# A transformer stack with several attention forms, routed experts and feed-forward layers

A Trainium2 kernel in Tile, and a series of changes to it. Each change is traced through the code, then its result is given.

The kernel works on 256 tokens of width 1024 as two row tiles. Dense weights stream from `wd` through a ring of `raw` tiles; ScalarE rounds each part of a tile to a high part, VectorE or GpSimd forms the low remainder, and `mm3` accumulates three matmuls per product in PSUM. Expert weights stream from `wm` as 24 chunks for each of eight groups of four experts: `moe_load` fills slots that `moe_tile` gives out in a cycle over `mslot`, and `moe_chunk` hands the chunks out in load order. After group 0 a `tc.If` block calls `overflow` when an expert has more than `CAP` = 32 tokens. Semaphores and slots come from tracked reads and writes, a slot passing on once its tile's last reader is done, and `pe_order` fixes the TensorE order where it is used, as in `dense_sq`.

## The inputs

The reference program's inputs, by name, type and shape:

~~~text
x: float32 [1, 256, 1024]
mem: float32 [1, 256, 1024]
norm_mix_w: float32 [1, 1024]
w_in: float32 [1, 1024, 3072]
attn_q_norm_w: float32 [1, 64]
attn_k_norm_w: float32 [1, 64]
ret_decay_f: float32 [1, 4]
ret_decay_b: float32 [1, 4]
ret_gn_w: float32 [1, 512]
w_out: float32 [1, 1024, 1024]
norm_mem_w: float32 [1, 1024]
norm_memkv_w: float32 [1, 1024]
w_mq: float32 [1, 1024, 1024]
w_mkv: float32 [1, 1024, 2048]
mem_q_norm_w: float32 [1, 256]
mem_k_norm_w: float32 [1, 256]
w_mo: float32 [1, 1024, 1024]
norm_moe_w: float32 [1, 1024]
w_group: float32 [1, 1024, 4]
w_router: float32 [1, 4, 1024, 8]
w_exp_gate: float32 [1, 32, 1024, 512]
w_exp_up: float32 [1, 32, 1024, 512]
w_exp_down: float32 [1, 32, 512, 1024]
w_in_2: float32 [2, 1024, 2208]
win_sink_2: float32 [2, 4]
mla_q_norm_2: float32 [2, 256]
mla_w_uq_2: float32 [2, 256, 384]
mla_kv_norm_2: float32 [2, 128]
mla_w_ukv_2: float32 [2, 128, 512]
ax_q_norm_2: float32 [2, 64]
ax_k_norm_2: float32 [2, 64]
diff_lambda_2: float32 [2, 4, 32]
diff_subln_2: float32 [2, 64]
w_out_2: float32 [2, 1024, 1024]
ffn_w_gu_2: float32 [2, 2, 1024, 5632]
ffn_w_down_2: float32 [2, 2, 2816, 1024]
ln_g_2: float32 [2, 3, 1024]
ln_b_2: float32 [2, 3, 1024]
~~~

## The kernel

This version passes the check below. Parts that the changes do not touch are left out, as marked.

~~~python
import math
from contextlib import ExitStack
import numpy as np
import concourse.bass as bass
import concourse.tile as tile
from concourse import mybir
F32 = mybir.dt.float32
F32R = mybir.dt.float32r
I32 = mybir.dt.int32
AF = mybir.ActivationFunctionType
OP = mybir.AluOpType
AX = mybir.AxisListType
S, D = 256, 1024
NT, NK = S // 128, D // 128
BIG = 1.0e30
N_EXP, CAP = 32, 32
FF = 512
D_FF = 2816
NFT = D_FF // 128
ALPHA = 4.0 ** 0.25
CH = 2048
HALVES = slice(0, 64), slice(64, 128)
M_EARLY, M_MID, M_LATE = 7, 6, 1
MIXERS = "BCHaDdAmw"
OUT = [k for k in MIXERS if k in "adwm"]
NAT, TAIL, PLACE = 2, 3, 4
WARM = 18
def _nat(w):
    k, n = w.shape
    out = []
    for c in range(0, n, 512):
        g = w[:, c:c + 512].reshape(k // 128, 128, -1).transpose(1, 0, 2)
        for i in range(0, k // 128, 4):
            out.append(g[:, i:i + 4])
    return out
def _sq(w, halves=(0, 1)):
    n = _nat(w)
    return [n[2 * c + h] for h in halves for c in range(2)]
def _trans(w):
    n = w.shape[1]
    g = w.reshape(NK, 128, n // 128, 128).transpose(1, 2, 0, 3)
    return [g[:, i:i + 2] for i in range(0, n // 128, 2)]
def _flat(chunks):
    return np.concatenate([np.ascontiguousarray(c).reshape(-1) for c in chunks])
def _cols(*ranges):
    return np.concatenate([np.arange(a, b) for a, b in ranges])
A_Q, A_K, A_V = 0, 256, 384
B_Q, B_KV, B_R = 512, 768, 896
C_Q, C_K, C_V = 928, 1184, 1312
D_Q, D_K, D_V = 1440, 1696, 1952
# ... lines 51 to 91 left out
def _pack_ffn(gu, down):
    g = gu.reshape(NK, 128, 2, NFT, 128).transpose(3, 1, 2, 0, 4)
    d = down.reshape(NFT // 2, 2, 128, D).transpose(0, 2, 1, 3)
    return [d[i] if kind == "d" else g[i].transpose(0, 2, 1, 3) if i < NAT else g[i] for kind, i in _ffn_order()]
# ... lines 96 to 104 left out
    def tok(m):
        return np.asarray(m, f).reshape(2, 128, S).transpose(1, 0, 2)
# ... lines 107 to 112 left out
    def rope(pos, dim):
        inv = (f(10000.0) ** (-np.arange(0, dim, 2, dtype=f) / f(dim))).astype(f)
        ang = pos.astype(f)[:, None] * inv[None, :]
        cs, sn = np.cos(ang).astype(f), np.sin(ang).astype(f)
        return np.concatenate([cs, cs], 1), np.concatenate([-sn, sn], 1)
# ... lines 118 to 125 left out
_VEC = ["norm_mix_w", "attn_q_norm_w", "attn_k_norm_w", "ret_decay_f", "ret_decay_b", "ret_gn_w", "norm_mem_w",
# ... lines 127 to 148 left out
class Net:
    def __init__(s, ctx, tc, a, out):
# ... lines 151 to 156 left out
        pool = lambda n, b, **k: ctx.enter_context(tc.tile_pool(name=n, bufs=b, **k))
# ... lines 158 to 163 left out
        s.ident = s.const.tile([128, 128], F32, name="ident")
        s.mhalf = s.const.tile([128, 8], F32, name="mhalf")
        nc.vector.memset(s.mhalf, -0.5)
    def bank(s, tag, name="ps"):
        return s.psum.tile([128, 512], F32, name=name, tag=tag, bufs=2)
    def turn(s, tags):
        tags.append(tags.pop(0))
        return tags[-1]
    def banks(s):
        return [[s.bank(t) for _ in range(2)] for t in "ab"]
    def stat(s, n, name="st"):
        return s.st.tile([128, n], F32, name=name, tag=f"st{n}", bufs={1: 12, 2: 32}.get(n, 8))
    def bcast(s, pool, name, n, off=0, tag=None, bufs=None, after=None):
        t = pool.tile([128, n], F32, name="bc_" + name, tag=tag or "bc_" + name, bufs=bufs)
        v = s.a[name]
        i = s.nc.sync.dma_start(t, bass.AP(tensor=v.tensor, offset=v.offset + off, ap=[[0, 128], [1, n]]))
        if after:
            s.issue_after(i, after)
        return t
    def column(s, pool, name, n, off=0, rep=1):
        t = pool.tile([n * rep, 1], F32, name="col_" + name)
        v = s.a[name]
        for r in range(rep):
            s.nc.sync.dma_start(t[r * n:(r + 1) * n],
                                  bass.AP(tensor=v.tensor, offset=v.offset + off, ap=[[1, n], [1, 1]]))
        return t
    def raw(s, width=CH, cuts=1):
        if s.ahead:
            return s.ahead.pop(0)
        t = s.ring.tile([128, CH], F32, name="raw", tag="raw")
        w = s.a["wd"]
        n = width // cuts
        for i in range(cuts):
            s.last_dma = s.nc.sync.dma_start(t[:, i * n:i * n + n], bass.AP(
                tensor=w.tensor, offset=w.offset + s.pos + i * n, ap=[[width, 128], [1, n]]))
        s.pos += 128 * width
        return t
    def weight(s, width=CH, parts=2, pool=None, own=None, cuts=1):
        r = s.raw(width, cuts)
        n = width // parts
        out = []
        for i in range(parts):
            if own and own[i]:
                h, l = own[i]
            elif pool:
                h, l = (pool.tile([128, n], F32R, name="own", tag=f"own{i}{j}") for j in range(2))
            else:
                h = s.wsp.tile([128, CH // 2], F32R, name="wh", tag="wh")
                l = s.wsp.tile([128, CH // 2], F32R, name="wl", tag="wl")
            rc = r[:, i * n:i * n + n]
            s.nc.scalar.activation(h[:, :n], rc, AF.Copy)
            s.nw += 1
            after = s.on_pool.pop(0) if s.on_pool else False
            eng = s.nc.gpsimd if after is not False or (s.pool_mod and s.nw % s.pool_mod == 0) else s.nc.vector
            i = eng.tensor_tensor(l[:, :n], rc, h[:, :n].bitcast(F32), op=OP.subtract)
            if eng is s.nc.gpsimd:
                s.pool_lo = i
            if after:
                s.issue_after(i, after)
            out.append((h, l))
        return out
    def own(s, p, i):
        return [[p.tile([128, CH // 2], F32R, name="own", tag=f"own{j}{k}{i}") for k in range(2)] for j in range(2)]
    def issue_after(s, i, j):
        s.tc.add_manual_dep(i.ins, j.ins.name, mybir.DependencyInfo(
            mybir.DependencyClass.NoSync, mybir.DependencyReason.DATA), reason="issue order")
    def plan(s, spec):
        s.on_pool = [{"-": None, "0": s.pows[-2], "1": s.pows[-1], "d": False}[c] for c in spec]
    def pe_order(s):
        return s.tc.manual_schedule(engines={mybir.EngineType.PE})
    def mm3(s, out, lh, ll, rh, rl, start, stop):
        mm = s.nc.tensor.matmul
        mm(out, lhsT=lh, rhs=rh, start=start, stop=False)
        mm(out, lhsT=lh, rhs=rl, start=False, stop=False)
        mm(out, lhsT=ll, rhs=rh, start=False, stop=stop)
    def dense_nat(s, x, n, done, stagger=False):
        xh, xl = x
        tag = s.turn(s.dense_tags)
        ps = [s.bank(tag) for _ in range(NT)]
        w = {}
        def part(t, c):
            if c not in w:
                w[c] = s.weight(4 * n)
            for j in range(4):
                k = 4 * c + j
                wh, wl = w[c][j // 2]
                tk = slice(t * 128, t * 128 + 128)
                cs = slice(j % 2 * n, j % 2 * n + n)
                s.mm3(ps[t][:, :n], xh[:, k, tk], xl[:, k, tk], wh[:, cs], wl[:, cs], k == 0, k == NK - 1)
            if c:
                done(t, ps[t])
        if stagger:
            for t in range(NT):
                for c in range(2):
                    part(t, c)
        else:
            for c in range(2):
                for t in range(NT):
                    part(t, c)
    def dense_sq(s, x, done, halves=(0, 1), own=None, ahead=None):
        xh, xl = x
        ps = s.banks()
        def part(i, t, c, w):
            tk = slice(t * 128, t * 128 + 128)
            for j in range(4):
                k = 4 * halves[i] + j
                wh, wl = w[j // 2]
                cs = slice(j % 2 * 512, j % 2 * 512 + 512)
                s.mm3(ps[t][c], xh[:, k, tk], xl[:, k, tk], wh[:, cs], wl[:, cs], i + j == 0, i + j == 4)
        for c in range(2):
            w = s.weight()
            for t in range(NT):
                part(0, t, c, w)
        w = [s.weight(own=own[2:] if own else None), s.weight(own=own and own[:2])]
        if ahead:
            ahead()
        with s.pe_order():
            for t in range(NT):
                for c in range(2):
                    part(1, t, c, w[c])
        for t in range(NT):
            for c in range(2):
                done(t, c, ps[t][c])
    def dense_trans(s, x, n, done):
        xh, xl = x
        w = s.weight(n * 1024, n)
# ... lines 290 to 296 left out
    def xsplit(s):
        h = s.xsp.tile([128, NK, S], F32R, name="xh", tag="xh")
        l = s.xsp.tile([128, NK, S], F32R, name="xl", tag="xl")
        return h, l
    def split(s, h, l, src, scale=None):
        nc = s.nc
        if scale is None:
            nc.scalar.activation(h, src, AF.Copy)
            nc.vector.tensor_tensor(l, src, h.bitcast(F32), op=OP.subtract)
        else:
            nc.scalar.activation(h, src, AF.Copy, scale=scale)
            nc.vector.scalar_tensor_tensor(l, src, scale, h.bitcast(F32), op0=OP.mult, op1=OP.subtract)
    def transpose4(s, src, n=4, tag="tr"):
        ps = s.bank(tag)
        for b in range(n):
            s.nc.tensor.transpose(ps[:, b * 128:b * 128 + 128], src[:, b * 128:b * 128 + 128], s.ident)
        return ps
    def tsplit(s, x, t, src, k0=0, n=8, tag="tr"):
        for k in range(0, n, 4):
            m = min(4, n - k)
            ps = s.transpose4(src[:, k * 128:], m, tag)
            tk = slice(t * 128, t * 128 + 128)
            s.split(x[0][:, k0 + k:k0 + k + m, tk], x[1][:, k0 + k:k0 + k + m, tk],
                    ps[:, :m * 128].rearrange("p (b c) -> p b c", b=m))
    def rsqrt(s, v, n, scale, eps):
        r = s.stat(n, "rv")
        s.nc.vector.tensor_scalar(r, v, scale, eps, op0=OP.mult, op1=OP.add)
        q = s.stat(n, "rq")
        s.last_pow = s.nc.gpsimd.tensor_tensor(q, r, s.mhalf[:, :n], op=OP.pow)
        return q
    def head_rstd(s, scratch, ps, heads, hd, eps):
        n = heads * hd
        s.nc.scalar.activation(scratch[:, :n], ps[:, :n], AF.Square)
# ... lines 330 to 332 left out
    def softmax(s, pool, ps, bias=None, slope=(1.0, 1.0), sink=None, norm=True, bufs=4):
        nc = s.nc
        mn = s.stat(2, "mn")
        p = pool.tile([128, 512], F32, name="pr", tag="pr", bufs=bufs)
# ... lines 337 to 368 left out
    def ptrans(s, pool, probs):
        pt = pool.tile([128, 4, S], F32, name="pt", tag="pt", bufs=2)
# ... lines 371 to 373 left out
        return pt
    def pv(s, out, v, pt, i, first=True, last=True):
        for j in range(NT):
            s.nc.tensor.matmul(out, lhsT=v(j), rhs=pt[:, 2 * i + j], start=first and j == 0, stop=last and j == 1)
    def scores(s, q, k):
        ps = s.bank("mm")
        for i in range(2):
            s.mm3(ps[:, i * S:i * S + S], q(i, 0), q(i, 1), k(i, 0), k(i, 1), True, True)
        return ps
    def pool(s, ctx, name, bufs=1, side=None):
        return ctx.enter_context(s.tc.tile_pool(name=name, bufs=bufs, side=side, reuse_waits="tile"))
    def residual_out(s, x, o, ahead=None):
        w = s.xsp.tile([128, NK, S], F32R, name="xw", tag="xh").rearrange("p k n -> p (k n)")
        def done(t, c, ps):
            xc = x[t][:, c * 512:c * 512 + 512]
            s.nc.vector.tensor_tensor(xc, ps, xc, op=OP.add)
        s.dense_sq(o, done, own=[None, (w[:, :CH // 2], w[:, CH // 2:])], ahead=ahead)
    def rms(s, p, x, w, out=None):
        nc = s.nc
        z = p.tile([128, D], F32, name="rms", tag="rms", bufs=2)
        q = s.rms_scale(z, x)
        for c in range(2):
            cs = slice(c * 512, c * 512 + 512)
            nc.vector.scalar_tensor_tensor(z[:, cs], x[:, cs], q, w[:, cs], op0=OP.mult, op1=OP.mult)
            yield c, z
    def rms_operand(s, src, name):
        hs = s.xsplit()
        with ExitStack() as ctx:
            p = s.pool(ctx, "rms")
            wn = s.bcast(p, name, D)
            for t in range(NT):
                for c, z in s.rms(p, src(p, t), wn):
                    s.tsplit(hs, t, z[:, c * 512:], k0=4 * c, n=4)
        return hs
    def mixer1(s):
        x = [s.xp.tile([128, D], F32, name="x", tag=f"x{t}") for t in range(NT)]
        hs = s.xsplit()
        with ExitStack() as ctx:
            p = s.pool(ctx, "rms")
            warm = p.tile([128, 512], F32R, name="warm")
            s.nc.vector.memset(warm.bitcast(F32), 0.0)
            ps = s.bank("mm")
            for _ in range(WARM):
                s.nc.tensor.matmul(ps, lhsT=warm[:, :128], rhs=warm, start=True, stop=True)
            for c in range(2):
                cs = slice(c * 512, c * 512 + 512)
                s.nc.sync.dma_start(x[0][:, cs], s.a["x"][:128, cs])
            s.nc.sync.dma_start(s.ident, s.a["ident"])
            s.nc.sync.dma_start(x[1], s.a["x"][128:])
            wn = s.bcast(p, "norm_mix_w", D)
            s.ahead = [s.raw(cuts=2)]
            for t in range(NT):
                for c, z in s.rms(p, x[t], wn):
                    s.tsplit(hs, t, z[:, c * 512:], k0=4 * c, n=4)
        o = s.xsplit()
        with ExitStack() as ctx:
            r = s.retention_start(ctx)
            with ExitStack() as c2:
                s.dilated(c2, hs, o)
            s.lambdas(r["p"])
            s.dense_tags = ["a", "b"]
            s.retention_proj(hs, r)
            s.dense_tags = ["a", "b"]
            s.mem_kv()
            s.on_pool = [None, False] * 3
            s.retention(r, o)
        s.residual_out(x, o)
        return x
    def zeros(s, ap):
        s.nc.gpsimd.memset(ap.bitcast(F32), 0.0)
    def head_normed(s, p, ps, heads, hd, eps, bufs=1):
        n = heads * hd
        y = p.tile([128, 512], F32, name="qn", tag="qn", bufs=bufs)
        r = s.head_rstd(y, ps, heads, hd, eps)
        s.nc.vector.tensor_tensor(y[:, :n].rearrange("p (h d) -> p h d", h=heads),
                                  ps[:, :n].rearrange("p (h d) -> p h d", h=heads),
                                  r[:, :, None].to_broadcast([128, heads, hd]), op=OP.mult)
        return y
    def dilated(s, ctx, hs, o):
        nc, a = s.nc, s.a
        p = s.pool(ctx, "attn1")
        qk = p.tile([128, 1], F32, name="qk")
        kt, qt = s.pair(p, "kt", 4, S), s.pair(p, "qt", 4, S)
        va = p.tile([128, 2, 512], F32, name="va")
        def kdone(t, ps):
            tp = s.transpose4(s.head_normed(p, ps, 8, 64, 1e-6)).rearrange("p (b c) -> p b c", b=4)
            tk = slice(t * 128, t * 128 + 128)
            s.split(kt[0][:, :, tk], kt[1][:, :, tk], tp)
        def qdone(t, ps):
            tp = s.transpose4(s.head_normed(p, ps, 8, 64, 1e-6)).rearrange("p (b c) -> p b c", b=4)
            tk = slice(t * 128, t * 128 + 128)
            s.split(qt[0][:, :, tk], qt[1][:, :, tk], tp, scale=qk)
        s.dense_nat(hs, 512, kdone, stagger=True)
        qw, kw = s.column(p, "attn_q_norm_w", 64, rep=2), s.column(p, "attn_k_norm_w", 64, rep=2)
        nc.gpsimd.tensor_tensor(qk, qw, kw, op=OP.mult)
        nc.gpsimd.tensor_scalar(qk, qk, -0.125, None, op0=OP.mult)
        s.dense_nat(hs, 512, qdone)
        s.dense_nat(hs, 512, lambda t, ps: nc.scalar.activation(va[:, t], ps, AF.Copy))
        for g in range(2):
            po = s.bank("b")
            for e, r in enumerate(HALVES):
                bias = p.tile([128, 2, 2, S], F32, name="bias", tag="bias", bufs=2)
                nc.sync.dma_start(bias, a["bias1"][:, 4 * g + 2 * e:4 * g + 2 * e + 2])
                probs = []
                for t in range(NT):
                    tk = slice(t * 128, t * 128 + 128)
                    ps = s.scores(lambda i, j: qt[j][r, 2 * g + i, tk], lambda i, j: kt[j][r, 2 * g + i])
                    probs.append(s.softmax(p, ps, [bias[:, i, t] for i in range(2)], bufs=3))
                pt = s.ptrans(p, probs)
                for i in range(2):
                    h = 4 * g + 2 * i + e
                    s.pv(po[r, i * S:i * S + S], lambda j: va[:, j, h * 64:h * 64 + 64], pt, i, i == 0, i == 1)
            s.split(o[0][:, 2 * g:2 * g + 2], o[1][:, 2 * g:2 * g + 2], po.rearrange("p (i c) -> p i c", i=2))
    def retention_start(s, ctx):
        p = s.pool(ctx, "ret")
        r = {"p": p}
        r["rqp"] = [p.tile([128, 2, 2, S], F32R, name=f"rqp{i}") for i in range(2)]
        r["rk"] = [p.tile([128, 2, S], F32R, name=f"rk{i}") for i in range(2)]
        r["rv"] = [p.tile([128, 512], F32, name=f"rv{t}") for t in range(NT)]
        r["gate"] = [p.tile([128, 512], F32, name=f"rg{t}") for t in range(NT)]
        r["gnw"] = s.bcast(p, "ret_gn_w", 512)
        r["lg"] = s.log_decay(p)
        for i in range(2):
            s.zeros(r["rqp"][i][0:64, :, 1, :])
            s.zeros(r["rqp"][i][64:128, :, 0, :])
        return r
    def retention_proj(s, hs, r):
        nc = s.nc
        rqp, rk = r["rqp"], r["rk"]
        def rqdone(i, ps):
            for e in range(2):
                pp = slice(64 * e, 64 * e + 64)
                s.split(rqp[0][pp, i, e, :], rqp[1][pp, i, e, :], ps[pp], scale=0.125)
        def rgdone(t, ps):
            nc.scalar.activation(r["gate"][t], ps, AF.Silu)
            nc.gpsimd.tensor_tensor(r["gate"][t], r["gate"][t], r["gnw"], op=OP.mult)
        s.dense_trans(hs, 2, rqdone)
        s.dense_trans(hs, 2, lambda i, ps: s.split(rk[0][:, i], rk[1][:, i], ps))
        s.dense_nat(hs, 512, lambda t, ps: nc.scalar.activation(r["rv"][t], ps, AF.Copy))
        s.dense_nat(hs, 512, rgdone)
    def log_decay(s, p):
        nc = s.nc
        d = p.tile([128, 8], F32, name="decay")
# ... lines 517 to 519 left out
        na = p.tile([128, 8], F32, name="lsna")
        nc.vector.scalar_tensor_tensor(na, d, -1.0, d, op0=OP.mult, op1=OP.min)
        z = p.tile([128, 8], F32, name="lsz")
        nc.scalar.activation(z, na, AF.Exp)
        w = p.tile([128, 8], F32, name="lsw")
# ... lines 525 to 527 left out
        w2 = p.tile([128, 8], F32, name="lsw2")
        nc.vector.tensor_tensor(w2, w, w, op=OP.mult)
        acc = p.tile([128, 8], F32, name="lsacc")
# ... lines 531 to 535 left out
        lg = p.tile([128, 8], F32, name="lg")
# ... lines 537 to 539 left out
    def retention(s, r, o):
        nc, lg = s.nc, r["lg"]
        with ExitStack() as ctx:
            p = s.pool(ctx, "ret2")
            dist = p.tile([128, 2, 2, S], F32, name="dist")
            nc.sync.dma_start(dist, s.a["dist"])
            def normed(t, y):
                mv = s.st.tile([128, 4, 2], F32, name="gmv", tag="gmv", bufs=2)
# ... lines 548 to 551 left out
                n = p.tile([128, 512], F32, name="rn", tag="rn", bufs=2)
# ... lines 553 to 564 left out
            for t in range(NT):
                y = s.bank("tr")
                tk = slice(t * 128, t * 128 + 128)
                for g in range(2):
                    ps = s.bank("mm")
                    dc = p.tile([128, NT, 2, 128], F32, name="dec", tag="dec", bufs=2)
# ... lines 571 to 574 left out
                    for e in range(2):
                        h = 2 * g + e
                        tmp = p.tile([128, NT, 128], F32, name="dtmp", tag="dtmp", bufs=2)
# ... lines 578 to 581 left out
                    rs = p.tile([128, NT, 2, 128], F32, name="rsc", tag="rsc", bufs=2)
# ... lines 583 to 590 left out
    def mem_kv(s):
        nc = s.nc
        def load(pool, t):
            m = pool.tile([128, D], F32, name="memx", tag="memx", bufs=2)
            nc.sync.dma_start(m, s.a["mem"][t * 128:t * 128 + 128])
            return m
# ... lines 597 to 601 left out
        for c in range(2):
            def done(t, ps):
                cs = slice(c * 512, c * 512 + 512)
                nc.scalar.activation(s.mv[:, t, cs], ps, AF.Copy)
            s.dense_nat(ms, 512, done)
    def mem_normed(s, p, dst, c, t, ps, w):
        y = p.tile([128, 512], F32, name="mqn", tag="pr", bufs=4 if w is not None else 1)
# ... lines 609 to 616 left out
    def memory(s, x, c0, cm):
# ... lines 618 to 621 left out
        with ExitStack() as ctx:
            p = s.pool(ctx, "attn2")
            mq = [p.tile([128, NK, S], F32R, name=f"mq{i}") for i in range(2)]
# ... lines 625 to 656 left out
    def moe_consts(s):
        nc, p = s.nc, s.moec
        wr = p.tile([128, NK, 37], F32, name="wr")
# ... lines 660 to 662 left out
        tri = p.tile([128, 128], F32, name="tri")
        nc.sync.dma_start(tri, s.a["tri"])
        ones = p.tile([128, 128], F32R, name="ones")
        nc.vector.memset(ones.bitcast(F32), 1.0)
        trir = p.tile([128, 128], F32R, name="trir")
        nc.vector.tensor_copy(trir, tri)
        slots = p.tile([128, 128], F32, name="slots")
        nc.gpsimd.iota(slots, pattern=[[1, 128]], base=0, channel_multiplier=0, allow_small_or_imprecise_dtypes=True)
        first = p.tile([128, N_EXP], F32, name="first")
        nc.gpsimd.iota(first, pattern=[[CAP, N_EXP]], base=1, channel_multiplier=0,
                       allow_small_or_imprecise_dtypes=True)
        base = p.tile([128, N_EXP // 4], F32, name="base")
        nc.gpsimd.iota(base, pattern=[[128, N_EXP // 4]], base=1, channel_multiplier=0,
                       allow_small_or_imprecise_dtypes=True)
        s.mconst = wr, wn, trir, ones, slots, first, base
    def moe_load(s, n):
        w = s.a["wm"]
        for _ in range(min(n, 24 * (N_EXP // 4) - s.mpos)):
            t = s.moe_tile()
            n = CH // (2 if s.mpos == 24 * (N_EXP // 4) - 1 else 1)
            for i in range(0, CH, n):
                j = s.nc.sync.dma_start(t[:, i:i + n], bass.AP(
                    tensor=w.tensor, offset=w.offset + s.mpos * 128 * CH + i, ap=[[CH, 128], [1, n]]))
                s.mdma.append(j)
                if s.mpos == 14:
                    s.issue_after(j, s.mdma[9])
            s.mpos += 1
            s.mq.append(t)
    def moe_tile(s):
        pool, tag = s.mslot[s.mturn % len(s.mslot)]
        s.mturn += 1
        return pool.tile([128, CH], F32, name="mraw", tag=tag)
    def moe_chunk(s):
        if s.mfree and s.mtaken != 23:
            s.moe_load(s.mfree)
            s.mfree = 0
        s.mfree += 1
        s.mtaken += 1
        return s.mq.pop(0)
    def moe_slots(s, pool, tags):
        s.mslot += [(pool, tag) for tag in tags]
        s.moe_load(len(tags))
    def moe_early(s, ctx):
        s.mslot, s.mpos, s.mturn, s.mfree, s.mtaken, s.mq, s.mdma = [], 0, 0, 0, 0, [], []
        s.moe_slots(s.pool(ctx, "mring0", side="right"), [f"m{i}" for i in range(M_EARLY)])
        s.moe_slots(s.xsp, ["xl"])
    def moe_start(s, ctx, c3, x):
        nc = s.nc
        wr, wn = s.mconst[:2]
        p = s.moeh
        rt = s.pool(c3, "route", side="right")
        s.moe_slots(s.xsp, ["xh", "xl", "xh"])
        s.moe_slots(s.pool(ctx, "mring3"), [f"m{i}" for i in range(M_LATE)])
        q = s.pool(ctx, "moeg")
        xg = q.tile([128, NK, 128], F32, name="xg")
        ht = s.pool(c3, "routeT")
        hT = ht.tile([128, NK, S], F32, name="hT")
        lg = s.bank("mm")
        r = []
        for t in range(NT):
            tk = slice(t * 128, t * 128 + 128)
            for c in range(2):
                k = 4 * c
                ps = s.transpose4(x[t][:, k * 128:], tag="a" if t else "tr")
                dst = hT[:, k:k + 4, tk]
                src = ps.rearrange("p (b c) -> p b c", b=4)
                if c:
                    nc.scalar.activation(dst, src, AF.Copy)
                else:
                    nc.vector.tensor_copy(dst, src)
            for k in range(NK):
                nc.tensor.matmul(lg[:, t * 36:t * 36 + 36], lhsT=hT[:, k, tk], rhs=wr[:, k, :36],
                                 start=k == 0, stop=k == NK - 1)
            r.append(s.rms_scale(xg.rearrange("p k n -> p (k n)"), x[t]))
        route = s.route(p, rt, lg, r)
        acc = s.banks()
        z = rt.tile([128, 128], F32R, name="zero")
        nc.vector.memset(z.bitcast(F32), 0.0)
        for t in range(NT):
            for c in range(2):
                for i in range(4):
                    nc.tensor.matmul(acc[t][c][:, i * 128:i * 128 + 128], lhsT=z, rhs=z, start=i == 0, stop=False)
        s.xr = xg[:, 6:]
        for t in range(NT):
            nc.scalar.activation(s.xr[:, t], x[t][:, :128], AF.Copy, scale=r[t])
        s.moe_onehots(q, 0, route[0])
        gates, most, late = s.route_gates(p, rt, *route, after=s.last_onehot)
        return q, xg, r, gates, acc, most, late
    def moe(s, ctx, x, qg, xg, r, gates, acc, most, late):
        nc = s.nc
        with ExitStack() as c2:
            q = s.pool(c2, "moew")
            s.moe_slots(s.pool(ctx, "mring2", side="right"), ["m"])
            NG = N_EXP // 4
            for g in range(NG):
                s.moe_group(q, qg, g, NG, x, r, gates, acc, xg)
                if g == 0:
                    cnt = nc.values_load(most, min_val=0, max_val=S)
                    with s.tc.If(cnt > CAP, preferred_fallthrough_block=False):
                        s.overflow(x, r, acc, late)
                    s.mturn -= 2
            for c in range(2):
                for t in range(NT):
                    xc = x[t][:, c * 512:c * 512 + 512]
                    nc.vector.tensor_tensor(xc, acc[t][c], xc, op=OP.add)
    def moe_onehots(s, q, g, sg):
        nc = s.nc
        slots = s.mconst[4]
        s.G = q.tile([128, NT, 128], F32, name="G", tag="G")
        e = q.tile([128, NT, 128], F32, name="ge", tag="ge")
        for t in range(NT):
            a, b = (sg[:, i, t, g:g + 1] for i in range(2))
            nc.vector.tensor_scalar(e[:, t], slots, a, None, op0=OP.is_equal)
            s.last_onehot = nc.vector.scalar_tensor_tensor(s.G[:, t], slots, b, e[:, t], op0=OP.is_equal, op1=OP.add)
    def moe_gather(s, q, g, x, r, gates, xg, k0, n):
        nc = s.nc
        wn = s.mconst[1]
        if g and not k0:
            s.moe_onehots(q, g, gates[0])
        first = not g and not k0
# ... lines 783 to 792 left out
    def moe_group(s, q, qg, g, NG, x, r, gates, acc, xg):
# ... lines 794 to 796 left out
        Gw, e = (q.tile([128, NT, 128], F32, name=n, tag=n) for n in ("Gw", "gwe"))
# ... lines 798 to 815 left out
        f = q.tile([128, FF], F32, name="mf", tag="my", bufs=2)
# ... lines 817 to 819 left out
        fT = q.tile([128, 4, 128], F32, name="fT", tag="fT")
        nc.scalar.activation(fT, ps.rearrange("p (b c) -> p b c", b=4), AF.Copy)
        ps = s.bank("tr")
        for t in range(NT):
            nc.tensor.transpose(ps[:, t * 128:t * 128 + 128], Gw[:, t], s.ident)
        gT = q.tile([128, S], F32, name="gT", tag="gT")
        nc.vector.tensor_copy(gT, ps[:, :S])
        for c in range(2):
            ps = s.bank("tr")
            for b in range(4):
                w = s.moe_chunk()
                for e in range(4):
                    nc.tensor.matmul(ps[32 * e:32 * e + 32], lhsT=fT[:, b, 32 * e:32 * e + 32],
                                     rhs=w[:, e * 512:e * 512 + 512], start=b == 0, stop=b == 3,
                                     tile_position=(0, 32 * e))
            y = q.tile([128, 512], F32, name="my", tag="my", bufs=2)
            nc.scalar.activation(y, ps, AF.Copy)
            for t in range(NT):
                nc.tensor.matmul(acc[t][c], lhsT=gT[:, t * 128:t * 128 + 128], rhs=y,
                                 start=False, stop=g == NG - 1)
    def rms_scale(s, scratch, x):
        nc = s.nc
        ss, b = s.stat(2, "ss"), s.stat(1, "ssb")
        for c in range(2):
            cs = slice(c * 512, c * 512 + 512)
            nc.scalar.activation(scratch[:, cs], x[:, cs], AF.Square, accum_out=ss[:, c:c + 1])
            if c == 0:
                nc.vector.tensor_scalar(b, ss[:, 0:1], 1.0 / D, 1e-6, op0=OP.mult, op1=OP.add)
        return s.rsqrt(ss[:, 1:2], 1, 1.0 / D, b)
    def route(s, keep, p, lg, r):
        nc, v = s.nc, s.nc.vector
        _, _, tri, ones, slots, first_slot, base = s.mconst
        E, NG = N_EXP, 4
        EG = E // NG
        T = lambda name, *shape: p.tile([128, NT] + list(shape), F32, name=name)
        lt = lg[:, :72].rearrange("p (t c) -> p t c", t=NT)
        gl, l4 = lt[:, :, :NG], lt[:, :, NG:].rearrange("p t (g e) -> p t g e", g=NG)
        el = p.tile([128, NT, NG, EG], F32, name="el")
        both = keep.tile([128, 2, NT, E], F32, name="choices")
        def first(src, m, n, name, o=None):
            big = lambda ap: ap[:, :, None].to_broadcast([128, m, n])
            x = p.tile([128, m], F32, name=name + "m")
            x4 = x.rearrange("p (t g) -> p t g", t=NT) if len(src.shape) == 4 else x
            v.tensor_reduce(x4, src, axis=AX.X, op=OP.max)
            q = p.tile([128, m, n], F32, name=name + "q")
            if len(src.shape) == 4:
                v.tensor_tensor(q.rearrange("p (t g) e -> p t g e", t=NT), src,
                                x4[:, :, :, None].to_broadcast([128, NT, m // NT, n]), op=OP.is_equal)
            else:
                v.tensor_tensor(q, src, big(x), op=OP.is_equal)
            v.scalar_tensor_tensor(q, q, -64.0, slots[:, None, :n].to_broadcast([128, m, n]), op0=OP.mult, op1=OP.add)
            i = p.tile([128, m], F32, name=name + "i")
            v.tensor_reduce(i, q, axis=AX.X, op=OP.min)
            if o is None:
                o = p.tile([128, m, n], F32, name=name + "o")
            v.tensor_tensor(o, q, big(i), op=OP.is_equal)
            return x, o
        o1, o2 = (both[:, i].rearrange("p t (g e) -> p (t g) e", g=NG) for i in range(2))
        m1, _ = first(l4, NT * NG, EG, "t1", o1)
        gm, gs = first(gl, NT, NG, "grp")
        v.scalar_tensor_tensor(el, both[:, 0].rearrange("p t (g e) -> p t g e", g=NG), -BIG, l4,
                               op0=OP.mult, op1=OP.add)
        m2, _ = first(el.rearrange("p t g e -> p (t g) e"), NT * NG, EG, "t2", o2)
        sel = gs.rearrange("p t g -> p (t g)")[:, :, None].to_broadcast([128, NT * NG, EG])
        v.tensor_tensor(o1, o1, sel, op=OP.mult)
        v.tensor_tensor(o2, o2, sel, op=OP.mult)
        used = p.tile([128, NT, E], F32R, name="used")
        v.tensor_tensor(used, both[:, 0], both[:, 1], op=OP.add)
        mm = nc.tensor.matmul
        ps = s.bank("mm")
        mm(ps[:, :2 * E], lhsT=tri, rhs=used.rearrange("p t e -> p (t e)"), start=True, stop=False)
        mm(ps[:, E:2 * E], lhsT=ones, rhs=used[:, 0], start=False, stop=True)
        rank = ps[:, :2 * E]
        ps = s.bank("tr")
        for t in range(NT):
            mm(ps[:, :E], lhsT=ones, rhs=used[:, t], start=t == 0, stop=t == 1)
        choices = both.rearrange("p i t e -> p i (t e)")
        q = p.tile([128, 2, NT * E], F32, name="slotq")
        place = lambda n: p.tile([128, 2, NT], F32, name=n)
        f, k = place("slotf"), place("slotk")
        red = lambda o: v.tensor_reduce(o.rearrange("p i t -> p (i t)"), q.rearrange("p i (t e) -> p (i t) e", t=NT),
                                        axis=AX.X, op=OP.add)
        v.tensor_tensor(q.rearrange("p i (t e) -> p (i t) e", t=NT), both.rearrange("p i t e -> p (i t) e"),
                        first_slot[:, None, :].to_broadcast([128, 2 * NT, E]), op=OP.mult)
        red(f)
        q = p.tile([128, 2, NT * E], F32, name="slotr")
# ... lines 906 to 909 left out
        sg = keep.tile([128, 2, NT, N_EXP // 4], F32, name="sg")
# ... lines 911 to 914 left out
    def route_gates(s, keep, p, sg, gl, gm, gs, m1, m2, both, rank, load, r, after):
        nc = s.nc
        class Late:
            def __getattr__(self, op):
                def issue(*a, **k):
                    i = getattr(nc.vector, op)(*a, **k)
                    s.issue_after(i, after)
                    return i
                return issue
        v = Late()
        E, NG = N_EXP, 4
        T = lambda name, *shape: p.tile([128, NT] + list(shape), F32, name=name)
# ... lines 927 to 940 left out
        rk = keep.tile([128, 2 * E], F32, name="rank")
        v.tensor_copy(rk, rank)
        most = keep.tile([128, 1], F32, name="most")
        v.tensor_reduce(most, load, axis=AX.X, op=OP.max)
        mosti = keep.tile([128, 1], I32, name="mosti")
# ... lines 946 to 950 left out
        w1, w2 = (keep.tile([128, NT], F32, name=n) for n in ("w1", "w2"))
# ... lines 952 to 1007 left out
    def lambdas(s, p):
        nc = s.nc
        s.nlam = []
        for l in range(2):
            lp = s.bcast(p, "diff_lambda_2", 128, l * 128, tag="lp").rearrange("p (i j d) -> p i j d", i=2, j=2)
            lm = p.tile([128, 2, 32], F32, name="lm", tag="lm")
            nc.gpsimd.tensor_tensor(lm, lp[:, :, 0], lp[:, :, 1], op=OP.mult)
            ls = p.tile([128, 2], F32, name="ls", tag="ls")
            nc.vector.tensor_reduce(ls, lm, axis=AX.X, op=OP.add)
            nc.scalar.activation(ls, ls, AF.Exp)
            nlam = s.const.tile([128, 1], F32, name=f"nlam{l}")
            nc.vector.tensor_tensor(nlam, ls[:, 1:2], ls[:, 0:1], op=OP.subtract)
            nc.vector.tensor_scalar(nlam, nlam, -(0.8 - 0.6 * math.exp(-0.3 * l)), None, op0=OP.add)
            s.nlam.append(nlam)
# ... lines 1022 to 1040 left out
    def ln_state(s, p, x, li):
        g, b = s.norm_weights(p, li)
        xa = []
        for t in range(NT):
            xa.append(p.tile([128, D], F32, name=f"xa{t}"))
# ... lines 1046 to 1048 left out
        st = [s.st.tile([128, 2 + 2 * t, 6], F32, name="lnst", tag=f"lnst{t}", bufs=2) for t in range(NT)]
# ... lines 1050 to 1061 left out
    def norm_weights(s, p, li):
        a = s.last_dma if li == 0 else None
        return s.bcast(p, "ln_g_2", D, li * D, tag="lng", after=a), s.bcast(p, "ln_b_2", D, li * D, tag="lnb", after=a)
    def ffn(s, x, hs, li, last):
        nc = s.nc
        with ExitStack() as ctx:
            p = s.pool(ctx, "ffn")
            acc = s.banks()
            hf = {}
            def down(t, c, i, w, part=slice(0, 512)):
                tk = slice(t * 128, t * 128 + 128)
                cs = slice(c * 512 + part.start, c * 512 + part.stop)
# ... lines 1074 to 1077 left out
            def up(i):
# ... lines 1079 to 1086 left out
                sg = p.tile([128, S], F32, name="sg", tag="sg", bufs=2)
                nc.scalar.activation(sg, ps[:, :S], AF.Silu)
                nc.vector.tensor_tensor(sg, ps[:, S:], sg, op=OP.mult)
                hf[i] = [p.tile([128, S], F32R, name=f"hf{u}", tag=f"hf{u}", bufs=10) for u in range(2)]
                s.split(hf[i][0], hf[i][1], sg)
            def first():
                ps = [s.bank("mm") for _ in range(NT)]
                ws = [s.weight(cuts=1 if li else 2) for _ in range(NAT)]
                for i in range(NAT):
                    hf[i] = [p.tile([128, S], F32R, name=f"hf{u}", tag=f"hf{u}", bufs=10) for u in range(2)]
                for t in range(NT):
                    tk = slice(t * 128, t * 128 + 128)
                    for i, w in enumerate(ws):
                        for k in range(NK):
                            wh, wl = w[k // 4]
                            cs = slice(k % 4 * 256, k % 4 * 256 + 256)
                            s.mm3(ps[t][:, i * 256:i * 256 + 256], hs[0][:, k, tk], hs[1][:, k, tk],
                                  wh[:, cs], wl[:, cs], k == 0, k == NK - 1)
                    pv = ps[t].rearrange("p (i u f) -> p i u f", i=2, u=2)[:, :NAT]
                    sg = p.tile([128, S], F32, name="sg", tag="sg", bufs=2)
                    sv = sg.rearrange("p (i f) -> p i f", i=2)[:, :NAT]
                    nc.scalar.activation(sv, pv[:, :, 0], AF.Silu)
                    nc.vector.tensor_tensor(sv, pv[:, :, 1], sv, op=OP.mult)
                    tp = s.transpose4(sg, NAT)
                    for i in range(NAT):
                        s.split(hf[i][0][:, tk], hf[i][1][:, tk], tp[:, i * 128:i * 128 + 128])
# ... lines 1113 to 1142 left out
    def mixer2(s, x, hs, l):
        o = s.xsplit()
        s.pool_mod = 0
        with ExitStack() as ctx:
# ... lines 1147 to 1149 left out
            rope = q.tile([128, 2, NT, 96], F32, name="rope")
# ... lines 1151 to 1179 left out
    def pair(s, p, name, *shape):
        return [p.tile([128] + list(shape), F32R, name=f"{name}{i}") for i in range(2)]
    def mixer2_state(s, p, l):
# ... lines 1183 to 1186 left out
        for n in ("wv", "cv", "mv", "dv"):
            m[n] = p.tile([128, NT, 128 if n in ("wv", "cv") else 256], F32, name=n)
        for n in ("wq", "cq", "dq", "dk"):
            m[n] = s.pair(p, n, 2, S)
        for n in ("mq", "mk"):
            m[n] = [p.tile([96, 4, S], F32R, name=f"{n}{i}") for i in range(2)]
# ... lines 1193 to 1198 left out
        sub = p.tile([128, 4, 64], F32, name="sub")
# ... lines 1200 to 1209 left out
        def vdone(t, ps):
            nc.scalar.activation(m["wv"][:, t], ps[:, :128], AF.Copy)
            nc.scalar.activation(m["dv"][:, t], ps[:, 128:384], AF.Copy)
        s.dense_nat(hs, 384, vdone)
    def window_proj(s, m, hs):
        wq, wk = m["wq"], m["wk"]
        s.dense_trans(hs, 2, lambda i, ps: s.split(wq[0][:, i], wq[1][:, i], ps, scale=m["qscale"][:, i:i + 1]))
        s.dense_trans(hs, 1, lambda i, ps: s.split(wk[0], wk[1], ps))
    def rope_apply(s, q, x, n, h, cos, sin):
        nc = s.nc
        t2 = q.tile([128, n, h], F32, name="ropet", tag=f"ropet{n * h}")
# ... lines 1221 to 1229 left out
    def mla_proj(s, q, m, hs, l, rope):
# ... lines 1231 to 1235 left out
        def bdone(t, ps):
            y = q.tile([128, 384], F32, name="by", tag="by", bufs=2)
# ... lines 1238 to 1243 left out
            k = q.tile([128, 32], F32, name=f"kr{t}")
# ... lines 1245 to 1250 left out
    def mla_heads(s, q, m, rope):
# ... lines 1252 to 1254 left out
        for t in range(NT):
# ... lines 1256 to 1260 left out
            y = q.tile([128, 4, 96], F32, name="my", tag="my", bufs=2)
# ... lines 1262 to 1271 left out
            y = q.tile([128, 4, 96], F32, name="my", tag="my", bufs=2)
# ... lines 1273 to 1282 left out
    def axial_proj(s, q, m, hs, l, rope):
        nc = s.nc
        tab = {}
        for name in ("ax_q_norm_2", "ax_k_norm_2"):
# ... lines 1287 to 1289 left out
            ws = q.tile([128, 2, 2, 16], F32, name="ws_" + name)
# ... lines 1291 to 1293 left out
            tab[name] = q.tile([128, 2, NT, 64], F32, name="t_" + name)
            for i, wt in enumerate((w, ws.rearrange("p n j d -> p (n j d)"))):
                nc.gpsimd.tensor_tensor(tab[name][:, i], rope[:, i, :, :64], wt[:, None, :].to_broadcast([128, NT, 64]),
                                        op=OP.mult)
        def done(t, ps):
            y = s.head_normed(q, ps, 6, 64, 1e-5, 2)
            y3 = y[:, :384].rearrange("p (h d) -> p h d", h=6)
            for name, h0, h1 in (("ax_q_norm_2", 0, 4), ("ax_k_norm_2", 4, 6)):
                s.rope_apply(q, y3[:, h0:h1], h1 - h0, 64, tab[name][:, 0, t], tab[name][:, 1, t])
            tp = s.transpose4(y, 3)
            tk = slice(t * 128, t * 128 + 128)
            s.split(m["cq"][0][:, :, tk], m["cq"][1][:, :, tk], tp[:, :256].rearrange("p (b c) -> p b c", b=2))
            s.split(m["ck"][0][:, tk], m["ck"][1][:, tk], tp[:, 256:384])
            nc.scalar.activation(m["cv"][:, t], ps[:, 384:], AF.Copy)
        s.dense_nat(hs, 512, done)
    def gqa(s, q, qt, kt, v, o, k0, bias=None, sink=None):
        for e, r in enumerate(HALVES):
            probs = []
# ... lines 1312 to 1341 left out
    def att_diff(s, q, m, o, l, k0):
        nc = s.nc
        dq, dk, dv = m["dq"], m["dk"], m["dv"]
        oT = q.tile([128, 2, S], F32, name="doT")
# ... lines 1346 to 1370 left out
        for t in range(NT):
# ... lines 1372 to 1374 left out
            y = q.tile([128, 256], F32, name="dy", tag="dy")
# ... lines 1376 to 1381 left out
def build(tc, a, out, stage=99):
    with ExitStack() as ctx:
        s = Net(ctx, tc, a, out)
        with ExitStack() as c0:
# ... lines 1386 to 1388 left out
            s.mk = [s.mem0.tile([128, NK, S], F32R, name="mk0", tag="mk0")]
            with ExitStack() as c1:
# ... lines 1391 to 1393 left out
                s.mv = p.tile([128, NT, D], F32, name="mv")
                s.mk.append(p.tile([128, NK, S], F32R, name="mk1"))
# ... lines 1396 to 1402 left out
        if stage > 3:
            with ExitStack() as c1:
# ... lines 1405 to 1407 left out
                s.far = p.tile([128, 2, NT, S], F32, name="far")
                s.qscale = p.tile([128, 4], F32, name="qscale")
# ... lines 1410 to 1417 left out
def kernel(**inputs):
# ... lines 1419 to 1422 left out
    a = {k: nc.dram_tensor(f"in_{k}", v.shape, mybir.dt.from_np(v.dtype), kind="ExternalInput").ap()
         for k, v in arrays.items()}
    out = nc.dram_tensor("out", (S, D), F32, kind="ExternalOutput").ap()
# ... lines 1426 to 1430 left out
~~~

## The check

Each version is built for the chip and then run in the instruction-level simulator with its race detector on. The run must end, and the outputs must be finite and agree with the reference within bounds. A version can fail by a data race (a PSUM bank conflict among them), a semaphore race, a deadlock, NaN or inf, wrong values, a read of memory that it has not written, or a refusal by the build. The simulator fills memory that was never written with NaN and refuses most reads of bytes that still belong to an earlier tile. Tile gives a tile its slot at its first write; tiles of one tag take their slots in the order in which the code first writes them, while other ready work may be reordered; a deadlock over slots is found when the kernel is built.

## Change 1, to the kernel above

~~~diff
--- before.py
+++ after.py
@@ -693,17 +693,15 @@
         s.mturn += 1
         return pool.tile([128, CH], F32, name="mraw", tag=tag)
     def moe_chunk(s):
-        if s.mfree and s.mtaken != 23:
-            s.moe_load(s.mfree)
-            s.mfree = 0
-        s.mfree += 1
-        s.mtaken += 1
+        if s.mbusy:
+            s.moe_load(1)
+        s.mbusy = True
         return s.mq.pop(0)
     def moe_slots(s, pool, tags):
         s.mslot += [(pool, tag) for tag in tags]
         s.moe_load(len(tags))
     def moe_early(s, ctx):
-        s.mslot, s.mpos, s.mturn, s.mfree, s.mtaken, s.mq, s.mdma = [], 0, 0, 0, 0, [], []
+        s.mslot, s.mpos, s.mturn, s.mbusy, s.mq, s.mdma = [], 0, 0, False, [], []
         s.moe_slots(s.pool(ctx, "mring0", side="right"), [f"m{i}" for i in range(M_EARLY)])
         s.moe_slots(s.xsp, ["xl"])
     def moe_start(s, ctx, c3, x):
~~~

`moe_chunk` now loads one chunk into the ring at each call after the first while chunks are left, in place of the `mfree` count that held loading back at `mtaken` 23, and `s.mturn -= 2` stays. Two things are to be checked: whether any slot `moe_tile` gives out for `overflow` holds only a chunk already read, and whether each `moe_load` after `s.mturn -= 2` lands on a slot already freed.

Filling a ring of L slots leaves `mturn` at L. Group 0 takes chunks 0 to 23, and `if s.mbusy:` skips only the first call, so calls 1 to 23 add 23 loads and `mturn` becomes L + 23. The kept `s.mturn -= 2` takes back two `moe_tile` calls made by `overflow`. These two get slots 23 and 24 modulo L. The first held chunk 23, which group 0 has read. The second holds chunk 24, loaded and still waiting in `mq`.

After the block `mturn` is L + 23 again. Call 24 would load into chunk 23's slot and call 25 into chunk 24's, each one call after its reader, so that arithmetic is in step.

It is never reached. The second `overflow` tile waits for the readers of chunk 24. Those are matmuls of group 1, which stands behind the `tc.If` block, and the block is scheduled as one unit that admits no outside work. The other unread chunks, 25 to L + 22, stay in their slots too, so group 1's reloads of `mring0` and the later rings wait as well: a deadlock over slots.

Verdict: it deadlocks.

Result: the version deadlocked.

~~~text
DeadlockException: Deadlock detected!
Tile mraw_3465 (needed by I-3466, InstDMACopy from kernel.py::684) is waiting for a slot of tag 'm1' of pool 'mring0' (bufs=1); all of that tag's slots are held by mraw_2676.
Tile mraw_3471 (needed by I-3472, InstDMACopy from kernel.py::684) is waiting for a slot of tag 'm2' of pool 'mring0' (bufs=1); all of that tag's slots are held by mraw_2686.
Tile mraw_3518 (needed by I-3519, InstDMACopy from kernel.py::684) is waiting for a slot of tag 'mk0' of pool 'mem0' (bufs=1); all of that tag's slots are held by mraw_2739.
Tile mraw_3487 (needed by I-3488, InstDMACopy from kernel.py::684) is waiting for a slot of tag 'm3' of pool 'mring0' (bufs=1); all of that tag's slots are held by mraw_2696.
[cut]
~~~

## Change 2, to the kernel above

~~~diff
--- before.py
+++ after.py
@@ -693,17 +693,15 @@
         s.mturn += 1
         return pool.tile([128, CH], F32, name="mraw", tag=tag)
     def moe_chunk(s):
-        if s.mfree and s.mtaken != 23:
-            s.moe_load(s.mfree)
-            s.mfree = 0
-        s.mfree += 1
-        s.mtaken += 1
+        if s.mbusy:
+            s.moe_load(1)
+        s.mbusy = True
         return s.mq.pop(0)
     def moe_slots(s, pool, tags):
         s.mslot += [(pool, tag) for tag in tags]
         s.moe_load(len(tags))
     def moe_early(s, ctx):
-        s.mslot, s.mpos, s.mturn, s.mfree, s.mtaken, s.mq, s.mdma = [], 0, 0, 0, 0, [], []
+        s.mslot, s.mpos, s.mturn, s.mbusy, s.mq, s.mdma = [], 0, 0, False, [], []
         s.moe_slots(s.pool(ctx, "mring0", side="right"), [f"m{i}" for i in range(M_EARLY)])
         s.moe_slots(s.xsp, ["xl"])
     def moe_start(s, ctx, c3, x):
@@ -760,7 +758,6 @@
                     cnt = nc.values_load(most, min_val=0, max_val=S)
                     with s.tc.If(cnt > CAP, preferred_fallthrough_block=False):
                         s.overflow(x, r, acc, late)
-                    s.mturn -= 2
             for c in range(2):
                 for t in range(NT):
                     xc = x[t][:, c * 512:c * 512 + 512]
~~~

`moe_chunk` now loads one chunk at each call after the first while chunks are left, without the `mfree` and `mtaken` counts, and `moe` no longer takes two off `mturn` after the `overflow` block. Two things are to be checked: whether the `mturn` left after `overflow` sends each `moe_load` to a slot already freed, and whether any slot `moe_tile` gives out for `overflow` has no unread chunk.

The prefill leaves `mturn` at L, the number of ring slots, and calls 1 to 23 of group 0 raise it to L + 23. `overflow` makes two `moe_tile` calls, the number the deleted `s.mturn -= 2` took back, so group 1 starts at L + 25. Its first call, number 24, loads into slot 25 modulo L, where chunk 25 waits for the next call. That slot is not free yet, and the loads of the calls after it, up to call L + 21, run two slots ahead in the same way. Such a load merely waits: chunk 25 is already in place, and the load brings chunk L + 23, which no call before L + 23 takes. No circle closes here.

The two `overflow` tiles get slots 23 and 24 modulo L. Chunk 23 has been read by group 0. Chunk 24 is still in `mq`, and only group 1 reads it, behind the `tc.If` block.

The block is one unit that cannot interleave with outside instructions. Its second tile waits for chunk 24's readers, and they wait for the block. Group 1's reloads, from chunk 25's slot onwards, find unread chunks and wait too, so the build deadlocks.

Verdict: it deadlocks.

Result: the version deadlocked.

~~~text
DeadlockException: Deadlock detected!
Tile mraw_3453 (needed by I-3454, InstDMACopy from kernel.py::684) is waiting for a slot of tag 'm1' of pool 'mring0' (bufs=1); all of that tag's slots are held by mraw_2676.
Tile mraw_3459 (needed by I-3460, InstDMACopy from kernel.py::684) is waiting for a slot of tag 'm2' of pool 'mring0' (bufs=1); all of that tag's slots are held by mraw_2686.
Tile mraw_3505 (needed by I-3506, InstDMACopy from kernel.py::684) is waiting for a slot of tag 'mk0' of pool 'mem0' (bufs=1); all of that tag's slots are held by mraw_2739.
Tile mraw_3465 (needed by I-3466, InstDMACopy from kernel.py::684) is waiting for a slot of tag 'm3' of pool 'mring0' (bufs=1); all of that tag's slots are held by mraw_2696.
[cut]
~~~

## Change 3, to the kernel above

~~~diff
--- before.py
+++ after.py
@@ -24,7 +24,7 @@
 MIXERS = "BCHaDdAmw"
 OUT = [k for k in MIXERS if k in "adwm"]
 NAT, TAIL, PLACE = 2, 3, 4
-WARM = 18
+WARM = 14
 def _nat(w):
     k, n = w.shape
     out = []
@@ -394,7 +394,7 @@
         q = s.rms_scale(z, x)
         for c in range(2):
             cs = slice(c * 512, c * 512 + 512)
-            nc.vector.scalar_tensor_tensor(z[:, cs], x[:, cs], q, w[:, cs], op0=OP.mult, op1=OP.mult)
+            nc.vector.scalar_tensor_tensor(z[:, cs], x[:, cs], q, w[c], op0=OP.mult, op1=OP.mult)
             yield c, z
     def rms_operand(s, src, name):
         hs = s.xsplit()
@@ -402,7 +402,7 @@
             p = s.pool(ctx, "rms")
             wn = s.bcast(p, name, D)
             for t in range(NT):
-                for c, z in s.rms(p, src(p, t), wn):
+                for c, z in s.rms(p, src(p, t), (wn[:, :512], wn[:, 512:])):
                     s.tsplit(hs, t, z[:, c * 512:], k0=4 * c, n=4)
         return hs
     def mixer1(s):
@@ -412,16 +412,25 @@
             p = s.pool(ctx, "rms")
             warm = p.tile([128, 512], F32R, name="warm")
             s.nc.vector.memset(warm.bitcast(F32), 0.0)
-            ps = s.bank("mm")
-            for _ in range(WARM):
-                s.nc.tensor.matmul(ps, lhsT=warm[:, :128], rhs=warm, start=True, stop=True)
+            one = p.tile([1, 128], F32, name="one")
+            s.nc.vector.memset(one, 1.0)
+            row = p.tile([1, D], F32, name="row")
             for c in range(2):
                 cs = slice(c * 512, c * 512 + 512)
                 s.nc.sync.dma_start(x[0][:, cs], s.a["x"][:128, cs])
+                if not c:
+                    s.nc.sync.dma_start(row, s.a["norm_mix_w"])
             s.nc.sync.dma_start(s.ident, s.a["ident"])
+            s.ahead = [s.raw(cuts=2)]
             s.nc.sync.dma_start(x[1], s.a["x"][128:])
-            wn = s.bcast(p, "norm_mix_w", D)
-            s.ahead = [s.raw(cuts=2)]
+            ps, wn = s.bank("mm"), [s.bank("b") for _ in range(2)]
+            with s.pe_order():
+                for i in range(WARM):
+                    if i == WARM - 4:
+                        for c in range(2):
+                            s.nc.tensor.matmul(wn[c], lhsT=one, rhs=row[:, c * 512:c * 512 + 512], start=True,
+                                               stop=True)
+                    s.nc.tensor.matmul(ps, lhsT=warm[:, :128], rhs=warm, start=True, stop=True)
             for t in range(NT):
                 for c, z in s.rms(p, x[t], wn):
                     s.tsplit(hs, t, z[:, c * 512:], k0=4 * c, n=4)
~~~

The change replaces the broadcast DMA of `norm_mix_w` in `mixer1` by a one-row DMA and two matmuls with `one` into PSUM, placed among 14 ordered warm-up matmuls. Two things are to be checked: whether `wn[c]` holds its half of the weights on all 128 partitions, and whether both banks of tag `"b"` stay untouched until `rms` last reads them.

`one` is a [1, 128] tile set to 1.0, and `row` is a [1, 1024] tile that one DMA fills with `norm_mix_w`. Each added matmul contracts over one partition, so `wn[c]` gets 1.0 × `row[0, c * 512 + n]` at column n of all 128 partitions. Its 512 fp32 columns are one 2 KiB bank. Both matmuls have `start=True` and `stop=True` on separate banks, and the 14 warm-up matmuls write a third bank, of tag `"mm"`, so nothing adds onto the weights.

`bank` has `bufs=2`, so `wn` holds both `"b"` slots. `rms` reads each bank twice, once per row tile. A later `"b"` tile, such as `po` in `dilated`, gets a slot only after those reads. The `pe_order` block orders 16 matmuls that need only the two memsets and the `row` DMA, and the transposes behind `rms` use tag `"tr"`, so no circle forms.

The Trainium skill, page "PSUM — Partial Sum Buffer", allows VectorE one tensor input from PSUM; here that is `w[c]`, with `x` in SBUF. `rms_operand` passes two [128, 512] halves, so `w[c]` fits there too.

Verdict: it passes the check.

Result: the version passed the check.
